# A change to a kernel

A Trainium2 kernel in raw Bass. Each change is traced through the code before it is run; then its result is given, and at the end why.

## The inputs

From the reference program:

~~~python
D_MODEL = 1024
BATCH = 1
SEQ = 1024
DEPTH = 1
CHUNK = 64
BLOCK = 128
N_META = 16
FRONT = BLOCK
META_START = FRONT - N_META
N_MIXERS = 3
SB_DIM = 128
SB_HEADS = D_MODEL // SB_DIM
DIFF_DIM = 128
DIFF_HEADS = D_MODEL // (2 * DIFF_DIM)
SWA_DIM = 64
SWA_Q_HEADS = D_MODEL // SWA_DIM
SWA_KV_HEADS = SWA_Q_HEADS // 8
SWA_GROUP = SWA_Q_HEADS // SWA_KV_HEADS
WINDOW = 128
WINDOW_CHUNKS = WINDOW // CHUNK
D_FF = 2816
ROPE_THETA = 10000.0
RMS_EPS = 1e-5
NEG = -1e30
HI = lax.Precision.HIGHEST
kernel_name = "hybrid_stickbreak_diff_swa_macaron"
_drawn_inputs = setup_inputs
def setup_inputs(seed: int = 0) -> dict:
    key = jax.random.key(seed)
    ks = jax.random.split(key, 19)
    n_sb = len(range(0, DEPTH, N_MIXERS))
    n_diff = len(range(1, DEPTH, N_MIXERS))
    n_swa = len(range(2, DEPTH, N_MIXERS))
    def normal(k, shape, scale):
        return scale * jax.random.normal(k, shape, jnp.float32)
    def gain(k, shape):
        return 1.0 + 0.02 * jax.random.normal(k, shape, jnp.float32)
    swa_cols = (SWA_Q_HEADS + 2 * SWA_KV_HEADS) * SWA_DIM
    return {
        "x": normal(ks[0], (BATCH, SEQ, D_MODEL), 1.0),
        "meta_tokens": normal(ks[1], (N_META, D_MODEL), 1.0),
        "ffn1_norm": gain(ks[2], (DEPTH, D_MODEL)),
        "ffn1_w_in": normal(ks[3], (DEPTH, D_MODEL, 2 * D_FF), D_MODEL ** -0.5),
        "ffn1_w_out": normal(ks[4], (DEPTH, D_FF, D_MODEL), D_FF ** -0.5),
        "mix_norm": gain(ks[5], (DEPTH, D_MODEL)),
        "ffn2_norm": gain(ks[6], (DEPTH, D_MODEL)),
        "ffn2_w_in": normal(ks[7], (DEPTH, D_MODEL, 2 * D_FF), D_MODEL ** -0.5),
        "ffn2_w_out": normal(ks[8], (DEPTH, D_FF, D_MODEL), D_FF ** -0.5),
        "sb_w_qkv": normal(ks[9], (n_sb, D_MODEL, 3 * SB_HEADS * SB_DIM), D_MODEL ** -0.5),
        "sb_w_o": normal(ks[10], (n_sb, SB_HEADS * SB_DIM, D_MODEL), D_MODEL ** -0.5),
        "diff_w_qkv": normal(ks[11], (n_diff, D_MODEL, 3 * DIFF_HEADS * 2 * DIFF_DIM), D_MODEL ** -0.5),
        "diff_lambda": normal(ks[12], (n_diff, 4, DIFF_DIM), 0.1),
        "diff_subln": gain(ks[13], (n_diff, 2 * DIFF_DIM)),
        "diff_w_o": normal(ks[14], (n_diff, DIFF_HEADS * 2 * DIFF_DIM, D_MODEL), D_MODEL ** -0.5),
        "swa_w_qkv": normal(ks[15], (n_swa, D_MODEL, swa_cols), D_MODEL ** -0.5),
        "swa_sinks": normal(ks[16], (n_swa, SWA_Q_HEADS), 0.5),
        "swa_w_o": normal(ks[17], (n_swa, SWA_Q_HEADS * SWA_DIM, D_MODEL), D_MODEL ** -0.5),
        "final_norm": gain(ks[18], (D_MODEL,)),
    }
def setup_inputs(seed=0):
    import zlib
    import numpy as np
    out = dict(_drawn_inputs(seed))
    spreads = {}
    factors = {'meta_tokens': 3.045,
     'ffn1_norm': 6.193,
     'mix_norm': 4.176,
     'ffn2_norm': 8.0,
     'final_norm': 2.901}
    for name, (base, spread) in spreads.items():
        noise = np.random.default_rng([zlib.crc32(name.encode()), seed]).standard_normal(out[name].shape)
        drawn = base * np.exp(spread * noise) if base else spread * noise
        out[name] = __import__('jax').numpy.asarray(drawn.astype(out[name].dtype))
    for name, factor in factors.items():
        out[name] = (out[name] * factor).astype(out[name].dtype)
    return out
~~~

## The kernel

This version passes the check below. Parts that the changes do not touch are left out, as marked.

~~~python
from contextlib import ExitStack
import concourse.bass as bass
from concourse import mybir
F32 = mybir.dt.float32
F32R = mybir.dt.float32r
ALU = mybir.AluOpType
ACT = mybir.ActivationFunctionType
P = 128
BANK = 512
FRAMES, META, D_MODEL = 1024, 16, 1024
TOKENS = FRAMES + META
KT = D_MODEL // P
# ... lines 13 to 15 left out
HK = KT // 2
HEADS = 8
EPS = 1e-5
Q_SCALE = float(P) ** -0.5
# ... lines 20 to 22 left out
FFN1, QKV, FFN2 = range(3)
HALF = (TOKENS // 2, TOKENS // 2, FRAMES // 2)
UNIT_CHUNKS = (2, 2, 1)
BLOCKS = (FF_TILES, 3 * HEADS // 2, FF_TILES)
UNITS = tuple(blocks - 1 for blocks in BLOCKS)
PRODUCTS = 7
TARGETS = "abcdadc"
SLOT_OF = (0, 1, 2, 3, 4, 5, 3)
UNIT_BANKS = ({"a": 0, "b": 6, "c": 2, "d": 4}, {"a": 4, "b": 0, "c": 6, "d": 2}, {"a": 1, "b": 2, "c": 3, "d": 5})
NORM_BANKS = ((6, 4), (0, 2), (2, 4))
# ... lines 33 to 43 stand in the diff
SLOT_FREE = {2: 5, 1: 6, 5: 7, 3: 8}
FIRST_WEIGHTS = (0, 4, 2, 1, 5, 3)
def hi_count(v, k):
    return SPLIT.index(v) * HK + k + 1
def over(u, v):
    return PRODUCTS * u + (MADE.index(v) if isinstance(u, int) and u == 0 else v) + 1
META_TILE = FRAMES // P
X_TILES = [range(0, 5), range(5, META_TILE + 1)]
TILES = META_TILE + 1
PAIR_ORDER = (3, 2, 1, 0)
BLOCK_STEPS = {6: [(6, 9)], 7: [(7, 9)], 4: [(4, 6), (6, 9)], 5: [(5, 9)],
               2: [(2, 5), (5, 9)], 3: [(3, 5), (5, 9)], 0: [(0, 3), (3, 6), (6, 9)], 1: [(1, 5), (5, 9)]}
STEPS = [(b, t0, t1) for pair in PAIR_ORDER for b in (2 * pair, 2 * pair + 1) for t0, t1 in BLOCK_STEPS[b]]
S = len(STEPS)
# ... lines 58 to 64 stand in the diff
VT_SLOTS = (5, 8, 11)
SPLIT_SLOTS = {3: ("k", 0), 5: ("k", 1), 7: ("q", 0), 9: ("q", 1)}
WO_SLOTS = {4: 0, 8: 1}
def step_cols(s):
    _, t0, t1 = STEPS[s]
    at, end = t0 * P, min(t1 * P, TOKENS)
    return at, end - at
def first_step(s):
    return s == 0 or STEPS[s - 1][0] != STEPS[s][0]
def last_step(s):
    return STEPS[s][2] == TILES
# ... lines 76 to 79 left out
def before(s):
    return s - 3 if s >= 3 else (-2, -1, -3)[s]
def row_before(s):
    row = ROW_OF[STEPS[s][0]]
    same = [t for t in range(S) if ROW_OF[STEPS[t][0]] == row and STEPS[t][0] != STEPS[s][0]]
    earlier = [t for t in same if t < s]
    return earlier[-1] if earlier else max(same) - S
MIX_SLOTS = [max(s for s in range(S) if pair_of(s) == place) + W_LAG for place in range(PAIRS)]
VT_HI_SLOTS = [s + 1 for s in VT_SLOTS]
V_PARTS = len(VT_ROUNDS) + 1
VT_NEEDED = (2, 3, 3, 4)
def score_at(s):
# ... lines 92 to 98 stand in the diff
          29: ((4, 0), (5, 0)), 30: ((6, 0),), 31: ((7, 0), (4, 1), (5, 1), (6, 1), (7, 1))}
TOTAL_AT = {19: 0, 22: 1, 25: 2, 27: 3}
SCALE_AT = {20: 0, 23: 1, 26: 2, 28: 3}
def out_bank(t, half):
    return 2 * (t % 2) + half if t < 4 else 4 * half + t - 4
def wait(engine, semaphore, value):
    if isinstance(value, int) and value <= 0:
        return
    engine.wait_ge(semaphore, value)
def build(nc, x, meta, gains_in, w1_in, w1_out, w2_in, w2_out, w_qkv, w_o, g_final, out):
    ctx = ExitStack()
    with ctx:
        def sbuf(name, shape, dtype):
            return ctx.enter_context(nc.sbuf_tensor(name, shape, dtype))
        def sem(name):
            return ctx.enter_context(nc.semaphore(name))
        h = sbuf("h", [P, KT, TOKENS], F32)
        def plain(name, at, cols):
# ... lines 117 to 123 stand in the diff
        mask = sbuf("mask", [P, 3 * P], F32R)
        ident = sbuf("ident", [P, P], F32)
        ones = sbuf("ones", [P, P], F32)
# ... lines 127 to 129 left out
        zero = sbuf("zero", [P, 1], F32)
        psum = ctx.enter_context(nc.psum_tensor("psum", [P, 8, BANK], F32))
        hidden_dram = nc.dram_tensor("hidden", (FF_TILES * P, TOKENS), F32).ap()
        qkv_dram = nc.dram_tensor("qkv", (3 * HEADS * P, META + TOKENS), F32).ap()[:, META:]
        def piece(arena, at, *dims):
# ... lines 135 to 137 left out
            flat = arena[:, at:at + size]
# ... lines 139 to 142 left out
            if len(dims) == 4:
                return flat.rearrange("p (a b c d) -> p a b c d", a=dims[0], b=dims[1], c=dims[2])
            return flat
        def banks(n, at):
            if UNIT_CHUNKS[n] == 1:
                return psum[:, at, 0:HALF[n]]
            return psum[:, at:at + 2, 0:HALF[n] // 2]
        def flat(n, ap):
            return ap if UNIT_CHUNKS[n] == 1 else ap.rearrange("p (c w) -> p c w", c=UNIT_CHUNKS[n])
# ... lines 152 to 160 stand in the diff
            return banks(n, UNIT_BANKS[n][name])
        sq_half = [piece(scratch, 4112, 2, HALF[n]) for n in range(3)]
        raw_gu = piece(scratch, 0, 2, KT, P)
        a11, a12 = raw_gu[:, 0, 0:HK], raw_gu[:, 0, HK:KT]
        a21, a22 = raw_gu[:, 1, 0:HK], raw_gu[:, 1, HK:KT]
        s3 = piece(scratch, 2048, HK, P)
        s2 = piece(scratch, 2560, HK, P)
        xy, c22, g0, g1, u0 = (scratch[:, 3072 + 520 * j:3072 + 520 * (j + 1)] for j in range(5))
# ... lines 169 to 175 stand in the diff
        raw_wo = [piece(scratch, at, HEADS, P) for at in (5672, 6712)]
        out_tiles = piece(scratch, 0, 4, D_MODEL)
        gain_row = piece(scratch, 4096, D_MODEL)
        square_out = piece(scratch, 6144, 2, BANK)
        ring = piece(arena, 0, 6, 2, HK, P)
        def region(j):
            at = 6 * 1024 + (PRODUCTS - 1 - j) * 4160
# ... lines 183 to 197 left out
        def row_part(s, at, n):
            row = ROW_OF[STEPS[s][0]]
            at -= (TILES - ROW_TILES[row]) * P
            return rows[row][:, at:at + n]
        const_set = sem("const_set")
        gains_loaded = sem("gains_loaded")
        x_loaded = [sem(f"x_loaded{i}") for i in range(META_TILE + 1)]
        x_transposed = sem("x_transposed")
        h_low = sem("h_low")
        h_high = sem("h_high")
        norms = [{name: sem(f"norm{n}_{name}") for name in
                  ("squared", "summed", "root", "rstd", "un", "hi", "lo", "lo_pool")} for n in range(3)]
        ffns = [{name: sem(f"ffn{n}_{name}") for name in
                 ("p_loaded", "p_hi", "p_lo", "p_used", "p_gate", "p_up", "w_loaded", "mixed", "w_hi", "w_lo", "used", "x_copied", "y", "w", "c22", "c21", "c12",
                  "silu0", "stored") + (("silu1", "hid0", "hid1", "d_loaded", "h_loaded", "d_hi", "h_hi",
                                         "d_lo", "h_lo", "down", "added") if n != QKV else ())}
                for n in range(3)]
        zero_set = sem("zero_set")
        k_loaded, q_loaded, v_loaded = sem("k_loaded"), sem("q_loaded"), sem("v_loaded")
# ... lines 217 to 223 stand in the diff
        w_transposed, w_t_hi, w_t_lo = sem("w_transposed"), sem("w_t_hi"), sem("w_t_lo")
        mixed = sem("mixed")
        o_hi, o_lo = sem("o_hi"), sem("o_lo")
        wo_loaded = [sem(f"wo_loaded{i}") for i in range(2)]
        wo_hi, wo_lo = sem("wo_hi"), sem("wo_lo")
        o_grouped, o_added = sem("o_grouped"), sem("o_added")
        out_transposed = sem("out_transposed")
        out_squared = sem("out_squared")
        out_total = sem("out_total")
        out_root = sem("out_root")
        out_rstd = sem("out_rstd")
        out_scaled = sem("out_scaled")
        out_stored = [sem(f"out_stored{i}") for i in range(4)]
# ... lines 237 to 240 left out
        def lo_made(engine, n, v, k):
            if v in LO_BY_DVE[n]:
                engine.wait_ge(norms[n]["lo"], HK * LO_BY_DVE[n].index(v) + k + 1)
            else:
                engine.wait_ge(norms[n]["lo_pool"], HK * LO_BY_POOL[n].index(v) + k + 1)
        block = ctx.enter_context(nc.Block())
        @block.sync
        def _(sp_eng):
            def load_x(t):
                rows = META if t == META_TILE else P
                src = meta[:, :] if t == META_TILE else x[t * P:(t + 1) * P, :]
                sp_eng.dma_start(x_tiles[0:rows, t, :], src).then_inc(x_loaded[t], 16)
# ... lines 253 to 263 left out
            def load_weights(n, u):
# ... lines 265 to 268 left out
                sp_eng.wait_ge(s["w_lo"], PRODUCTS * u - 2)
                sp_eng.dma_start(raw_gu[:, 1], up).then_inc(s["w_loaded"], 16)
            def store_plain(n):
# ... lines 272 to 277 left out
                for done, count, tile, begin, src in parts_of:
                    rows = (qkv_dram if n == QKV else hidden_dram)[tile * P:(tile + 1) * P, begin:begin + half]
                    sp_eng.wait_ge(s[done], count)
                    sp_eng.dma_start(rows, src[:, 0:half]).then_inc(s["stored"], 16)
            def store_hidden(n, u):
                s, half = ffns[n], HALF[n]
                rows = hidden_dram[bass.ds((u + 1) * P, P), :]
                sp_eng.wait_ge(s["hid0"], u + 1)
                sp_eng.dma_start(rows[:, 0:half], u0[:, 0:half]).then_inc(s["stored"], 16)
                sp_eng.wait_ge(s["hid1"], u + 1)
                sp_eng.dma_start(rows[:, half:2 * half], c22[:, 0:half]).then_inc(s["stored"], 16)
            def store_qkv(u):
                s, half = ffns[QKV], HALF[QKV]
                for done, tile, begin, src in (("silu0", 0, half, g0), ("c22", BLOCKS[QKV], 0, g1),
                                               ("c21", BLOCKS[QKV], half, u0), ("c12", 0, 0, c22)):
                    rows = qkv_dram[bass.ds((u + 1 + tile) * P, P), begin:begin + half]
                    sp_eng.wait_ge(s[done], u + 1)
                    sp_eng.dma_start(rows, src[:, 0:half]).then_inc(s["stored"], 16)
# ... lines 296 to 299 left out
            def load_hidden(n, i):
                s = ffns[n]
                rows = hidden_dram[bass.ds(i * (2 * P), 2 * P), 0:2 * HALF[n]].rearrange("(t p) d -> p t d", p=P)
                sp_eng.dma_start(raw_h[:, :, 0:2 * HALF[n]], rows).then_inc(s["h_loaded"], 16)
            def ffn(n):
# ... lines 305 to 310 left out
                sp_eng.wait_ge(s["w_lo"], PRODUCTS * (UNITS[n] - 1) + 5)
                sp_eng.wait_ge(s["mixed"], 4 * UNITS[n])
# ... lines 313 to 329 left out
            def load_k(hd):
                rows_of = qkv_dram[bass.ds((hd + HEADS) * P, P), :]
                frames, metas = rows_of[:, META:], rows_of[:, 0:META]
                wait(sp_eng, k_lo, 2 * hd)
                sp_eng.dma_start(raw_k[:, 0:FRAMES], frames).then_inc(k_loaded, 16)
                sp_eng.dma_start(raw_k[:, FRAMES:], metas).then_inc(k_loaded, 16)
            def load_q(hd):
                frames = qkv_dram[bass.ds(hd * P, P), META:]
                wait(sp_eng, q_lo, 2 * hd)
                sp_eng.dma_start(raw_q, frames).then_inc(q_loaded, 16)
            def load_v(hd):
                rows_of = qkv_dram[bass.ds((hd + 2 * HEADS) * P, P), :]
                frames, metas = rows_of[:, META:], rows_of[:, 0:META]
                wait(sp_eng, v_transposed, len(VT_ROUNDS) * hd)
# ... lines 344 to 358 left out
            sp_eng.wait_ge(ffns[QKV]["stored"], 64 * UNITS[QKV])
# ... lines 360 to 370 left out
            sp_eng.wait_ge(w_transposed, S * HEADS)
# ... lines 372 to 378 left out
            for t in range(4, OUT_TILES):
                for half in range(2):
                    cols = slice(half * BANK, (half + 1) * BANK)
# ... lines 382 to 387 left out
        def _(pool):
# ... lines 389 to 398 left out
            def weight_lo(n, v, count):
                slot, source = ring[:, SLOT_OF[v]], (a11, s2, a21, s3, a12, a22, s2)[v]
                pool.wait_ge(ffns[n]["w_hi"], count)
                nc.gpsimd.tensor_tensor(slot[:, 1], source, slot[:, 0].bitcast(F32), ALU.subtract)\
                    .then_inc(ffns[n]["w_lo"], 1)
            def plain_weights(n):
                for i, (half, up) in enumerate(PLAIN_SLOT):
                    slot = ring[:, PLAIN_SLOT[half, up]]
                    pool.wait_ge(ffns[n]["p_hi"], i + 1)
                    nc.gpsimd.tensor_tensor(slot[:, 1], (a11, a12, a21, a22)[2 * half + up],
                                            slot[:, 0].bitcast(F32), ALU.subtract).then_inc(ffns[n]["p_lo"], 1)
            def rows_lo(n, v):
# ... lines 411 to 418 stand in the diff
            def units(n):
                s = ffns[n]
                def mix(out, in0, in1, op):
                    nc.gpsimd.tensor_tensor(out, in0, in1, op).then_inc(s["mixed"], 1)
                plain_weights(n)
                if n == FFN1:
                    rows_lo(n, 0)
                pool.wait_ge(s["w_loaded"], 32)
                mix(s3, a11, a21, ALU.subtract)
# ... lines 428 to 430 left out
                mix(s2, a21, a11, ALU.subtract)
                weight_lo(n, 0, 1)
                weight_lo(n, 4, 2)
                if n != FFN1:
# ... lines 435 to 441 stand in the diff
                mix(s2, a12, s2, ALU.subtract)
                weight_lo(n, 5, 5)
                weight_lo(n, 3, 6)
                for at, v in enumerate((0, 6, 1, 2, 4, 5)):
                    weight_lo(n, v, 7 + at)
                with pool.Fori(1, UNITS[n] - 1) as u:
                    for at, v in enumerate((3, 0, 6, 1, 2, 4, 5)):
                        weight_lo(n, v, PRODUCTS * u + 6 + at)
            def last_weight_lo(n, v, count):
                slot = ring[:, SLOT_OF[v]]
                pool.wait_ge(ffns[n]["w_hi"], PRODUCTS * (UNITS[n] - 1) + count)
                nc.gpsimd.tensor_tensor(slot[:, 1], {3: s3, 6: s2}[v], slot[:, 0].bitcast(F32), ALU.subtract)\
                    .then_inc(ffns[n]["w_lo"], 1)
# ... lines 455 to 473 left out
            def split(name, part, hd, j):
                dst, src, half, done, lo = ((k[j], raw_k, TOKENS // 2, k_hi, k_lo) if name == "k" else
                                            (q[j], raw_q, FRAMES // 2, q_hi, q_lo))
                cols = slice(part * half, (part + 1) * half)
                pool.wait_ge(done, 2 * hd + part + 1)
                nc.gpsimd.tensor_tensor(dst[:, 1, cols], src[:, cols], dst[:, 0, cols].bitcast(F32), ALU.subtract)\
                    .then_inc(lo, 1)
            def split_wo(dt):
                pool.wait_ge(wo_hi, dt + 1)
                nc.gpsimd.tensor_tensor(wo[dt][:, 1], raw_wo[dt % 2], wo[dt][:, 0].bitcast(F32), ALU.subtract)\
                    .then_inc(wo_lo, 1)
            def head(hd, j, last=False):
# ... lines 486 to 493 stand in the diff
                        split_wo(WO_SLOTS[s])
            units(FFN1)
            down(FFN1)
# ... lines 497 to 506 stand in the diff
                    head(2 * i + 2 - j, j)
            head(HEADS - 1, 1, last=True)
            for dt in range(2, KT):
                split_wo(dt)
            units(FFN2)
            down(FFN2)
        @block.scalar
        def _(act):
            def take_high(c):
                for t in X_TILES[c]:
                    cols = META if t == META_TILE else P
                    act.wait_ge(x_transposed, t + 1)
                    src = psum[:, 2 * (t % 2) + 1, :].rearrange("p (k c) -> p k c", k=4)[:, :, 0:cols]
                    nc.scalar.activation(h[:, 4:8, t * P:t * P + cols], src, ACT.Copy).then_inc(h_high, 1)
                act.wait_ge(h_high, X_TILES[c][-1] + 1)
                act.wait_ge(h_low, X_TILES[c][-1] + 1)
# ... lines 523 to 532 stand in the diff
                        .then_inc(norms[n]["hi"], 1)
            def norm_halves(n, tile_ready, orders=(range(KT), range(KT))):
                s, half = norms[n], HALF[n]
                def square(c, kt, m):
                    wait(act, s["summed"], m - 1)
# ... lines 538 to 548 left out
                for c in range(2):
                    for at, kt in enumerate(orders[c]):
                        if n == FFN2 and KT * c + at == RING_FREE + 1:
                            plain_weights(n)
                        if (n, c, at) in ((QKV, 1, KT - 2), (FFN2, 1, HK)):
# ... lines 554 to 560 stand in the diff
                        plain_weights(n)
# ... lines 562 to 569 stand in the diff
                source = (a11, s2, a21, s3, a12, a22, s2)[v]
                nc.scalar.activation(ring[:, SLOT_OF[v], 0], source, ACT.Copy).then_inc(ffns[n]["w_hi"], 1)
            def early_weights(n):
# ... lines 573 to 575 left out
            def plain_weights(n):
                s = ffns[n]
                if n == FFN2:
                    act.wait_ge(o_grouped, RING_FREE)
                act.wait_ge(s["p_loaded"], 32)
                for half, up in PLAIN_SLOT:
                    nc.scalar.activation(ring[:, PLAIN_SLOT[half, up], 0], (a11, a12, a21, a22)[2 * half + up], ACT.Copy)\
                        .then_inc(s["p_hi"], 1)
            def units(n):
                s, half = ffns[n], HALF[n]
                ffn, last_unit = n != QKV, UNITS[n] - 1
                def product_over(u, v):
# ... lines 588 to 597 stand in the diff
                    if ffn:
                        nc.scalar.activation(flat(n, g0[:, 0:half]), target(n, "a"), ACT.Silu).then_inc(s["silu0"], 1)
                    else:
                        act.wait_ge(s["stored"], 64 * u + 64)
                        nc.scalar.activation(flat(n, g0[:, 0:half])[:, ::-1, ::-1], target(n, "a"), ACT.Copy)\
                            .then_inc(s["silu0"], 1)
                def silu_second(u):
                    act.wait_ge(s["c12"], u + 1)
# ... lines 606 to 613 stand in the diff
                    else:
                        nc.scalar.activation(out[:, ::-1, ::-1], bank, ACT.Copy).then_inc(s["p_gate"], 1)
                def first_weight(v):
                    if SLOT_OF[v] in SLOT_FREE:
                        act.wait_ge(s["p_used"], SLOT_FREE[SLOT_OF[v]])
                    weight_hi(n, v)
                def first_unit():
                    split_rows(n, 7)
                    plain_gate(0)
                    split_rows(n, 6)
                    split_rows(n, 2)
# ... lines 625 to 636 stand in the diff
                    weight_hi(n, 0)
                    act.wait_ge(s["mixed"], 4)
                    product_over(0, 3)
# ... lines 640 to 646 left out
                def unit(u, last):
                    act.wait_ge(s["used"], PRODUCTS * u)
# ... lines 649 to 672 left out
            def down_hi(n, i, j):
                s = ffns[n]
                act.wait_ge(s["d_loaded"], 16 * i + 16)
                nc.scalar.activation(wd[j][:, 0], raw_d, ACT.Copy).then_inc(s["d_hi"], 1)
# ... lines 677 to 681 left out
            def down(n):
                s = ffns[n]
                downs = KT * (len(ALL_CHUNKS) if n == FFN1 else len(FRAME_CHUNKS))
                act.wait_ge(s["used"], PRODUCTS * (UNITS[n] - 1) + 4)
# ... lines 686 to 704 left out
            def split(name, part, hd, j):
                dst, src, half, loaded, count, hi = ((k[j], raw_k, TOKENS // 2, k_loaded, 32, k_hi) if name == "k" else
                                                     (q[j], raw_q, FRAMES // 2, q_loaded, 16, q_hi))
                cols = slice(part * half, (part + 1) * half)
                act.wait_ge(loaded, count * (hd + 1))
                nc.scalar.activation(dst[:, 0, cols], src[:, cols], ACT.Copy).then_inc(hi, 1)
            def split_wo(dt):
                if dt < 4:
                    act.wait_ge(scored, S * (HEADS - 1 if dt < 2 else HEADS))
# ... lines 714 to 718 left out
                nc.scalar.activation(wo[dt][:, 0], raw_wo[dt % 2], ACT.Copy).then_inc(wo_hi, 1)
            def transposed_hi(t, hd):
                block, t0, t1 = STEPS[t]
                place = pair_of(t)
                act.wait_ge(w_transposed, S * hd + t + 1)
                wait(act, mixed, PAIRS * hd + place - 1)
                dst = w_t[place % 2][:, 0, t0 - block // 2 * 2:t1 - block // 2 * 2, odd(t) * P:(odd(t) + 1) * P]
                src = psum[:, WT_BANKS[t % 2], 0:(t1 - t0) * P].rearrange("p (t c) -> p t c", c=P)
                nc.scalar.activation(dst, src, ACT.Copy).then_inc(w_t_hi, 1)
# ... lines 728 to 741 left out
            def head(hd, j, first=False, last=False):
                for s in range(S):
# ... lines 744 to 749 left out
                            mix_hi(place, hd)
                    if s in VT_HI_SLOTS:
                        take_v(VT_HI_SLOTS.index(s), hd)
# ... lines 753 to 763 stand in the diff
                        split_wo(WO_SLOTS[s])
            def take_v(r, hd):
                t0, t1 = VT_ROUNDS[r]
                whole = min(t1, META_TILE)
                act.wait_ge(v_transposed, len(VT_ROUNDS) * hd + r + 1)
                wait(act, mixed, PAIRS * hd)
                src = psum[:, VT_BANK, 0:(whole - t0) * P].rearrange("p (t d) -> p t d", d=P)
                nc.scalar.activation(v[:, 0, t0:whole, :], src, ACT.Copy).then_inc(v_hi, 1)
                if t1 > META_TILE:
# ... lines 773 to 779 stand in the diff
            head(0, 0, first=True)
            with act.Fori(0, HEADS // 2 - 1) as i:
                for j in (1, 0):
# ... lines 783 to 793 left out
            def square_out_of(t, half):
                m = OUT_ORDER.index((t, half))
                act.wait_ge(out_transposed, m + 1)
                wait(act, out_squared, m - 1)
                nc.scalar.activation(square_out[:, m % 2, :], psum[:, out_bank(t, half), :], ACT.Square,
                                     accum_out=stats[:, t, half:half + 1]).then_inc(out_squared, 1)
            def root_out_of(t):
                act.wait_ge(out_total, t + 1)
                nc.scalar.activation(stats[:, t, 3:4], stats[:, t, 2:3], ACT.Sqrt, scale=1.0 / D_MODEL,
                                     bias=eps[:, 0:1]).then_inc(out_root, 1)
            act.wait_ge(ffns[FFN2]["h_lo"], FF_PAIRS)
# ... lines 805 to 817 left out
        def _(dve):
            nc.vector.memset(eps[:], EPS).then_inc(zero_set, 1)
            nc.vector.memset(zero[:], 0.0).then_inc(zero_set, 1)
            for t in range(META_TILE + 1):
                cols = META if t == META_TILE else P
                dve.wait_ge(x_transposed, t + 1)
                src = psum[:, 2 * (t % 2), :].rearrange("p (k c) -> p k c", k=4)[:, :, 0:cols]
                nc.vector.tensor_copy(h[:, 0:4, t * P:t * P + cols], src).then_inc(h_low, 1)
# ... lines 826 to 829 left out
            def rows(n, name):
                (kt, c), half = ROWS[name], HALF[n]
                dve.wait_ge(norms[n]["rstd"], c + 1)
                for k in range(HK):
                    nc.vector.scalar_tensor_tensor(out=part(n, name, k),
                                                   in0=flat(n, h[:, kt + k, c * half:(c + 1) * half]),
                                                   scalar=gains[:, n, kt + k:kt + k + 1],
                                                   in1=banks(n, NORM_BANKS[n][c]),
                                                   op0=ALU.mult, op1=ALU.mult).then_inc(norms[n]["un"], 1)
            def combine(n, name, in0, in1, over_split=None):
                for k in range(HK):
                    dve.wait_ge(norms[n]["un"], STEPS_TO[name] - HK + k + 1)
                    if over_split is not None:
                        lo_made(dve, n, over_split, k)
                    nc.vector.tensor_tensor(part(n, name, k), part(n, in0, k), part(n, in1, k), ALU.subtract)\
# ... lines 845 to 850 stand in the diff
                                            flat(n, ins[:, 0, k].bitcast(F32)), ALU.subtract)\
                        .then_inc(norms[n]["lo"], 1)
            def combinations(n):
                def plain_up(c):
                    f, half = ffns[n], HALF[n]
                    dve.wait_ge(f["p_used"], 4 + 4 * c)
                    if n == QKV:
                        out, bank = flat(n, (u0, g1)[c][:, 0:half]), target(n, "cd"[c])
                        nc.vector.tensor_copy(out[:, ::-1, ::-1], bank).then_inc(f["p_up"], 1)
                    else:
                        dve.wait_ge(f["p_gate"], c + 1)
                        nc.vector.tensor_tensor(flat(n, (u0, c22)[c][:, 0:half]), flat(n, (g0, g1)[c][:, 0:half]),
                                                target(n, "cd"[c]), ALU.mult).then_inc(f["p_up"], 1)
                rows(n, "B12")
                rows(n, "B22")
# ... lines 866 to 876 stand in the diff
            def add_share(n, chunks, i, c, dt):
                (at, cols), m = chunks[c], c * KT + dt
                dve.wait_ge(ffns[n]["down"], KT * len(chunks) * i + m + 1)
                nc.vector.scalar_tensor_tensor(out=h[:, dt, at:at + cols], in0=psum[:, 4 + m % 4, 0:cols],
                                               scalar=0.5, in1=h[:, dt, at:at + cols],
                                               op0=ALU.mult, op1=ALU.add).then_inc(ffns[n]["added"], 1)
            def units(n):
                s, half = ffns[n], HALF[n]
                ffn, last_unit = n != QKV, UNITS[n] - 1
                def add(out, in0, bank, done, reverse=False):
# ... lines 887 to 889 left out
                    nc.vector.tensor_tensor(dst, flat(n, in0[:, 0:half]), target(n, bank), ALU.add).then_inc(s[done], 1)
                def mix(out, in0, in1, op):
                    nc.vector.tensor_tensor(out, in0, in1, op).then_inc(s["mixed"], 1)
                def product_over(u, v):
                    dve.wait_ge(s["used"], over(u, v))
                def unit(u, last):
# ... lines 896 to 907 left out
                    if not last:
                        dve.wait_ge(s["w_loaded"], 32 * u + 64)
                        dve.wait_ge(s["w_lo"], PRODUCTS * u + 6)
# ... lines 911 to 914 left out
                        dve.wait_ge(s["w_lo"], PRODUCTS * u + 8)
                        mix(s2, a21, a11, ALU.subtract)
                    product_over(u, 5)
                    if ffn:
# ... lines 919 to 921 left out
                        nc.vector.tensor_tensor(u0[:, 0:half], g0[:, 0:half], u0[:, 0:half], ALU.mult).then_inc(s["hid0"], 1)
                    else:
                        add(u0, xy, "d", "c21", reverse=True)
                    if not last:
                        dve.wait_ge(s["w_lo"], PRODUCTS * u + 11)
# ... lines 927 to 933 left out
                    else:
                        dve.wait_ge(s["c22"], u + 1)
# ... lines 936 to 953 left out
            def take_v(r, hd):
# ... lines 955 to 960 left out
                if t1 > META_TILE:
                    at = (META_TILE - t0) * P
                    nc.vector.tensor_tensor(v[0:META, 1, META_TILE, :], psum[0:META, VT_BANK, at:at + P],
                                            v[0:META, 0, META_TILE, :].bitcast(F32), ALU.subtract).then_inc(v_lo, 1)
            def transposed_lo(t, hd):
# ... lines 966 to 968 left out
                dve.wait_ge(w_t_hi, S * hd + t + 1)
# ... lines 970 to 972 left out
            def mix_lo(place, hd):
                cols = slice(PAIR_ORDER[place] * 2 * P, (PAIR_ORDER[place] + 1) * 2 * P)
                bank = MIX_BANKS[place % 2]
# ... lines 976 to 981 left out
                nc.vector.tensor_tensor(dst, src, hi.bitcast(F32), ALU.subtract).then_inc(o_lo, 1)
# ... lines 983 to 988 left out
            def head(hd, first=False):
                for s in range(S):
                    if not first:
# ... lines 992 to 994 left out
                    for place in range(PAIRS):
                        if MIX_SLOTS[place] + 1 == s:
                            mix_lo(place, hd)
# ... lines 998 to 1005 stand in the diff
                            dve.wait_ge(w_transposed, S * hd + row_before(s) + 1)
                        begin = 1.0
# ... lines 1008 to 1014 stand in the diff
                cols = slice((1 - chunk) * BANK, (2 - chunk) * BANK)
                dve.wait_ge(o_grouped, n + 1)
                nc.vector.tensor_tensor(h[:, dt, cols], psum[:, O_BANKS[n % 4], :][:, ::-1], h[:, dt, cols], ALU.add)\
# ... lines 1018 to 1032 left out
            dve.wait_ge(ffns[QKV]["used"], PRODUCTS * UNITS[QKV])
# ... lines 1034 to 1044 left out
                add_output(n)
            for n in range(KT, 2 * KT):
                if n == KT + 3:
# ... lines 1048 to 1056 stand in the diff
            down(FFN2, FRAME_CHUNKS)
            def total(t):
                dve.wait_ge(out_squared, OUT_ORDER.index((t, 1)) + 1)
                nc.vector.tensor_tensor(stats[:, t, 2:3], stats[:, t, 0:1], stats[:, t, 1:2], ALU.add)\
                    .then_inc(out_total, 1)
            def scale_rows(t):
# ... lines 1063 to 1069 left out
                for half in range(2):
                    cols = slice(half * BANK, (half + 1) * BANK)
                    nc.vector.scalar_tensor_tensor(out=out_tiles[:, t % 4, cols], in0=psum[:, out_bank(t, half), :],
                                                   scalar=stats[:, t, 3:4], in1=gain_row[:, cols],
                                                   op0=ALU.mult, op1=ALU.mult).then_inc(out_scaled, 1)
            def last_turns():
                s, groups = ffns[FFN2], 2 * KT * (FF_PAIRS - 2)
                for q in range(4 * KT):
                    at, dt = q // (2 * KT) * BANK, q % KT
                    dve.wait_ge(s["down"], groups + q + 1)
                    nc.vector.scalar_tensor_tensor(out=h[:, dt, at:at + BANK], in0=psum[:, 4 + dt % 4, :],
                                                   scalar=0.5, in1=h[:, dt, at:at + BANK],
                                                   op0=ALU.mult, op1=ALU.add).then_inc(s["added"], 1)
# ... lines 1083 to 1093 left out
        def _(pe):
# ... lines 1095 to 1099 left out
            def transpose_x(c):
                for t in X_TILES[c]:
                    rows = META if t == META_TILE else P
# ... lines 1103 to 1111 left out
            def sums(n, c, ats=range(KT)):
                s, bank = norms[n], NORM_BANKS[n][c]
                for at in ats:
# ... lines 1115 to 1117 left out
                    cols = half // parts_of
# ... lines 1119 to 1123 left out
            def units(n):
                s = ffns[n]
                cols = HALF[n] // UNIT_CHUNKS[n]
                def multiply(v, kts):
# ... lines 1128 to 1134 left out
                    if kts[-1] == HK - 1:
                        last.then_inc(s["used"], 1)
                def plain_unit():
# ... lines 1138 to 1141 left out
                    for i, ((half, up), v, name) in enumerate(PLAIN):
# ... lines 1143 to 1145 left out
                        elif i == 4:
                            pe.wait_ge(norms[n]["un"], STEPS_TO["B22"] + HK)
# ... lines 1148 to 1155 left out
                        last.then_inc(s["p_used"], 1)
                def first_unit():
                    for v in MADE:
                        pe.wait_ge(s["w_lo"], {0: 1, 4: 2, 2: 3, 1: 4, 5: 5, 3: 6, 6: 8}[v])
                        if v in (0, 1):
                            pe.wait_ge(s["p_gate"], v + 1)
                        elif v in (2, 3):
                            pe.wait_ge(s["p_up"], v - 1)
# ... lines 1164 to 1167 left out
                        else:
                            pe.wait_ge(s["c22"], 1)
# ... lines 1170 to 1172 left out
                def unit(u):
                    pe.wait_ge(s["w_lo"], PRODUCTS * u)
                    pe.wait_ge(s["silu0"], u)
                    multiply(0, range(HK))
                    pe.wait_ge(s["w_lo"], PRODUCTS * u + 2)
                    pe.wait_ge(s["y"], u)
                    multiply(1, range(HK))
                    pe.wait_ge(s["w_lo"], PRODUCTS * u + 3)
                    wait(pe, s["c12"], u)
                    multiply(2, range(HK))
                    pe.wait_ge(s["w_lo"], PRODUCTS * u + 6)
                    wait(pe, s["c21"], u)
# ... lines 1185 to 1189 left out
                    if isinstance(u, int) and u == UNITS[n] - 1:
                        pe.wait_ge(s["w_lo"], PRODUCTS * UNITS[n])
                    else:
                        pe.wait_ge(s["w_lo"], PRODUCTS * u + 8)
                    pe.wait_ge(s["c22"], u + 1)
# ... lines 1195 to 1200 left out
            def down_phase(n, chunks):
                s, adds = ffns[n], KT * len(chunks)
                def down(i, j, c, norm=None):
                    at, cols = chunks[c]
# ... lines 1205 to 1221 left out
                pe.wait_ge(s["c21"], UNITS[n])
# ... lines 1223 to 1236 left out
            def transpose_out(t, half):
# ... lines 1238 to 1242 left out
                elif t >= 4 and half == 0:
                    pe.wait_ge(s["added"], 2 * KT * FF_PAIRS - HK)
# ... lines 1245 to 1339 left out
            def output_group(n):
                chunk, dt = O_ORDER[n]
                cols = slice(chunk * BANK, (chunk + 1) * BANK)
# ... lines 1343 to 1393 left out
~~~

## The check

Each version is built for the chip and then run in the instruction-level simulator with its race detector on. The run must end, and the outputs must be finite and agree with the reference within bounds. A version can fail by a data race, a semaphore race, a deadlock, NaN or inf, wrong values, a read of memory that it has not written, or a refusal by the build. The simulator fills memory that was never written with NaN and refuses most reads of bytes that still belong to an earlier tile.

## Change 1, to the kernel above

~~~diff
--- before.py
+++ after.py
@@ -33,11 +33,11 @@
 PART_OF = ("B11", "T2", "T1", "T3", "B21", "T4", "B22", "B12")
 MADE = (0, 4, 2, 3, 1, 5, 6)
 SPLIT = (0, 4, 7, 6, 2, 3, 1, 5)
-REGION_OF = ((0, 1, 2, 3, 4, 5, 6, 1), (4, 6, 0, 2, 5, 1, 3, 6), (0, 1, 3, 4, 2, 5, 6, 1))
+REGION_OF = ((0, 1, 2, 3, 4, 5, 6, 3), (4, 6, 0, 2, 5, 1, 3, 2), (0, 1, 3, 4, 2, 5, 6, 4))
 STEPS_TO = {"B11": 0, "B21": 4, "B12": 8, "B22": 12, "T1": 16, "T3": 20, "T2": 24, "T4": 28}
 ROWS = {"B11": (0, 0), "B21": (HK, 0), "B12": (0, 1), "B22": (HK, 1)}
-LO_BY_DVE = ((4, 6, 3, 1, 5), (6, 3, 1, 5), (6, 3, 1, 5))
-LO_BY_POOL = ((0, 7, 2), (0, 4, 7, 2), (0, 4, 7, 2))
+LO_BY_DVE = ((4, 6, 2, 3, 1, 5), (6, 2, 3, 1, 5), (6, 2, 3, 1, 5))
+LO_BY_POOL = ((0, 7), (0, 4, 7), (0, 4, 7))
 PLAIN = (((0, 0), 0, "a"), ((1, 0), 0, "c"), ((0, 1), 4, "a"), ((1, 1), 4, "c"),
          ((0, 0), 7, "b"), ((1, 0), 7, "d"), ((0, 1), 6, "b"), ((1, 1), 6, "d"))
 PLAIN_SLOT = {(0, 0): 2, (0, 1): 5, (1, 0): 1, (1, 1): 3}
@@ -58,7 +58,6 @@
 PAIRS = len(PAIR_ORDER)
 ROW_AT, ROW_TILES = (0, 9 * P, 17 * P), (9, 8, 4)
 ROW_OF = {6: 2, 7: 0, 4: 1, 5: 2, 2: 0, 3: 1, 0: 0, 1: 1}
-BETA_AT = (7736, 2688, 3088)
 SCORE_BANKS, WT_BANKS, MIX_BANKS, VT_BANK = (0, 1, 2), (3, 4), (5, 6), 7
 T_LAG, SPLIT_LAG, W_LAG = 3, 4, 6
 VT_ROUNDS = ((6, 9), (2, 6), (0, 2))
@@ -92,7 +91,7 @@
     return P if step_cols(s)[1] < 2 * P else 0
 O_ORDER = [(1, dt) for dt in range(KT)] + [(0, dt) for dt in (4, 5, 0, 1, 2, 3, 6, 7)]
 O_BANKS = (6, 7, 0, 1)
-RING_FREE, INPUT_FREE, LATE_INPUT_FREE = 10, 12, 14
+RING_FREE, INPUT_FREE = 10, 12
 OUT_TILES = FRAMES // P
 OUT_ORDER = [(t, half) for t in range(4) for half in range(2)] + [(t, half) for half in range(2) for t in range(4, 8)]
 OUT_AT = {17: ((0, 0), (0, 1)), 20: ((1, 0), (1, 1)), 23: ((2, 0), (2, 1)), 25: ((3, 0), (3, 1)),
@@ -117,7 +116,7 @@
             with nc.sbuf_tensor(name + "_at", [P, at], F32), nc.sbuf_tensor(name, [P, cols], F32) as there:
                 return there
         plain_x = plain("plain_x", 6 * 1024, (META_TILE + 1) * D_MODEL)
-        plain_regions = {j: plain(f"plain{j}", 6 * 1024 + (PRODUCTS - 1 - j) * 4160, 4160) for j in range(1, 6)}
+        plain_regions = {j: plain(f"plain{j}", 6 * 1024 + (PRODUCTS - 1 - j) * 4160, 4160) for j in (1, 5, 6)}
         arena = sbuf("arena", [P, 35392], F32R)
         scratch = sbuf("scratch", [P, 8320], F32)
         ident_r = sbuf("ident_r", [P, P], F32R)
@@ -152,9 +151,7 @@
         def part(n, name, k):
             if name in ("B11", "T1"):
                 return flat(n, scratch[:, 5672 + k * HALF[n]:5672 + (k + 1) * HALF[n]])
-            if name == "B21":
-                return flat(n, (xy, c22, u0, scratch[:, 7752:])[k][:, 0:HALF[n]])
-            v, low = {"B12": (3, 1), "T3": (3, 1), "B22": (5, 0), "T2": (5, 0), "T4": (5, 1)}[name]
+            v, low = {"B21": (1, 0), "B12": (1, 1), "T3": (1, 1), "B22": (5, 0), "T2": (5, 0), "T4": (5, 1)}[name]
             at = (low * HK + k) * HALF[n]
             return flat(n, plain_regions[REGION_OF[n][v]][:, at:at + HALF[n]])
         def target(n, name):
@@ -169,7 +166,6 @@
         raw_d = piece(scratch, 0, 2, D_MODEL)
         raw_h = piece(scratch, 5672, 2, TOKENS)
         rows = [scratch[:, at:at + tiles * P] for at, tiles in zip(ROW_AT, ROW_TILES)]
-        beta = [scratch[:, at:at + cols] for at, cols in zip(BETA_AT, (BANK, 400, 400))]
         raw_v = piece(scratch, 3592, TOKENS)
         raw_k = piece(scratch, 5672, TOKENS)
         raw_q = piece(scratch, 6712, FRAMES)
@@ -217,7 +213,6 @@
         k_hi, k_lo, q_hi, q_lo = sem("k_hi"), sem("k_lo"), sem("q_hi"), sem("q_lo")
         v_transposed, v_hi, v_lo = sem("v_transposed"), sem("v_hi"), sem("v_lo")
         scored = sem("scored")
-        broken = sem("broken")
         kept = sem("kept")
         left = sem("left")
         weights = sem("weights")
@@ -411,8 +406,6 @@
                 for k in range(HK):
                     ins = inputs(n, v)
                     pool.wait_ge(norms[n]["hi"], hi_count(v, k))
-                    if (n, v, k) == (FFN2, 4, HK - 1):
-                        pool.wait_ge(o_grouped, LATE_INPUT_FREE + 1)
                     nc.gpsimd.tensor_tensor(flat(n, ins[:, 1, k]), part(n, PART_OF[v], k),
                                             flat(n, ins[:, 0, k].bitcast(F32)), ALU.subtract)\
                         .then_inc(norms[n]["lo_pool"], 1)
@@ -435,7 +428,6 @@
                     rows_lo(n, 0)
                     rows_lo(n, 4)
                 rows_lo(n, 7)
-                rows_lo(n, 2)
                 weight_lo(n, 2, 3)
                 weight_lo(n, 1, 4)
                 pool.wait_ge(s["w_lo"], 4)
@@ -486,8 +478,15 @@
                 for s in range(S):
                     at, n = step_cols(s)
                     row = row_part(s, at, n)
+                    behind = row_part(s, at + 1, n)
                     pool.wait_ge(left, S * hd + s + 1)
-                    nc.gpsimd.tensor_tensor(row, beta[s % 3][:, 0:n], row, ALU.mult).then_inc(weights, 1)
+                    if first_step(s):
+                        key = row[:, 0:1]
+                        nc.gpsimd.tensor_tensor(key, key, key, ALU.subtract)
+                        row, behind = row[:, 1:], behind[:, 1:]
+                    else:
+                        pool.wait_ge(weights, S * hd + s)
+                    nc.gpsimd.tensor_tensor(row, row, behind, ALU.subtract).then_inc(weights, 1)
                     if s in SPLIT_SLOTS and not last:
                         split(*SPLIT_SLOTS[s], hd + 1, 1 - j)
                     if s in WO_SLOTS and last:
@@ -497,10 +496,10 @@
             units(QKV)
             last_weight_lo(QKV, 3, 6)
             last_weight_lo(QKV, 6, 7)
+            for part_of in (("k", 0), ("k", 1), ("q", 0), ("q", 1)):
+                split(*part_of, 0, 0)
             pool.wait_ge(ffns[QKV]["w_lo"], PRODUCTS * UNITS[QKV])
             nc.gpsimd.memset(scratch[:, 0:21 * P], 0.0).then_inc(const_set, 1)
-            for part_of in (("k", 0), ("k", 1), ("q", 0), ("q", 1)):
-                split(*part_of, 0, 0)
             head(0, 0)
             with pool.Fori(0, HEADS // 2 - 1) as i:
                 for j in (1, 0):
@@ -523,10 +522,12 @@
             def split_rows(n, v):
                 for k in range(HK):
                     act.wait_ge(norms[n]["un"], STEPS_TO[PART_OF[v]] + k + 1)
-                    if n == FFN2 and v in (0, 4):
-                        act.wait_ge(o_grouped, INPUT_FREE if v == 0 else LATE_INPUT_FREE)
+                    if n == FFN2 and v == 0:
+                        act.wait_ge(o_grouped, INPUT_FREE)
+                    elif v == 3:
+                        act.wait_ge(ffns[n]["p_used"], 6)
                     elif v == 1:
-                        act.wait_ge(ffns[n]["p_used"], 6)
+                        act.wait_ge(norms[n]["un"], STEPS_TO["T4"] + k + 1)
                     elif v == 5:
                         lo_made(act, n, 1, k)
                     nc.scalar.activation(flat(n, inputs(n, v)[:, 0, k]), part(n, PART_OF[v], k), ACT.Copy)\
@@ -554,7 +555,6 @@
                             split_rows(n, 0)
                         if (n, c, at) == (FFN2, 1, KT - 2):
                             early_weights(n)
-                            split_rows(n, 4)
                         tile_ready(c, kt)
                         square(c, kt, KT * c + at)
                     if n == FFN1 and c == 0:
@@ -562,8 +562,7 @@
                     if n == FFN1 and c == 1:
                         split_rows(n, 0)
                     root(c)
-                if n != FFN2:
-                    split_rows(n, 4)
+                split_rows(n, 4)
                 if n == FFN1:
                     early_weights(n)
             def weight_hi(n, v):
@@ -588,10 +587,7 @@
                     act.wait_ge(s["used"], over(u, v))
                 def copy_x(u):
                     product_over(u, 0)
-                    if isinstance(u, int) and u == 0:
-                        act.wait_ge(s["p_up"], 2)
-                    else:
-                        act.wait_ge(s["c12"], u)
+                    wait(act, s["c12"], u)
                     nc.scalar.activation(flat(n, xy[:, 0:half]), target(n, "a"), ACT.Copy).then_inc(s["x_copied"], 1)
                 def first_out(u):
                     product_over(u, 4)
@@ -606,8 +602,6 @@
                     nc.scalar.activation(g1[:, 0:half], g1[:, 0:half], ACT.Silu).then_inc(s["silu1"], 1)
                 def plain_gate(c):
                     act.wait_ge(s["p_used"], 3 + 4 * c)
-                    if n == QKV and c == 1:
-                        act.wait_ge(norms[n]["un"], STEPS_TO["T4"] + HK)
                     out, bank = flat(n, (g0, (g1 if ffn else c22))[c][:, 0:half]), target(n, "ab"[c])
                     if ffn:
                         nc.scalar.activation(out, bank, ACT.Silu).then_inc(s["p_gate"], 1)
@@ -625,12 +619,12 @@
                     act.wait_ge(s["mixed"], 3)
                     first_weight(2)
                     first_weight(1)
-                    split_rows(n, 3)
                     plain_gate(1)
                     first_weight(5)
                     first_weight(3)
+                    copy_x(0)
+                    split_rows(n, 3)
                     split_rows(n, 1)
-                    copy_x(0)
                     split_rows(n, 5)
                     first_out(0)
                     act.wait_ge(s["w_loaded"], 64)
@@ -753,11 +747,7 @@
                     at, n = step_cols(s)
                     bank = psum[:, SCORE_BANKS[s % 3], score_at(s):score_at(s) + n]
                     act.wait_ge(scored, S * hd + s + 1)
-                    if not (first and before(s) < 0):
-                        act.wait_ge(weights, S * hd + before(s) + 1)
-                    nc.scalar.activation(beta[s % 3][:, 0:n], bank, ACT.Sigmoid, scale=Q_SCALE).then_inc(broken, 1)
-                    act.wait_ge(broken, S * hd + s + 1)
-                    nc.scalar.activation(bank, beta[s % 3][:, 0:n], ACT.Copy, scale=-1.0, bias=1.0).then_inc(kept, 1)
+                    nc.scalar.activation(bank, bank, ACT.Sigmoid, scale=-Q_SCALE).then_inc(kept, 1)
                     if s in SPLIT_SLOTS and not last:
                         split(*SPLIT_SLOTS[s], hd + 1, 1 - j)
                     if s in WO_SLOTS and last:
@@ -773,7 +763,7 @@
                     at = (META_TILE - t0) * P
                     nc.scalar.activation(v[0:META, 0, META_TILE, :], psum[0:META, VT_BANK, at:at + P], ACT.Copy)\
                         .then_inc(v_hi, 1)
-            act.wait_ge(ffns[QKV]["used"], PRODUCTS * UNITS[QKV])
+            act.wait_ge(ffns[QKV]["used"], PRODUCTS * (UNITS[QKV] - 1) + 3)
             nc.scalar.preload_act_table(ACT.Sigmoid)
             for part_of in (("k", 0), ("k", 1), ("q", 0), ("q", 1)):
                 split(*part_of, 0, 0)
@@ -845,6 +835,8 @@
                         .then_inc(norms[n]["un"], 1)
             def rows_lo(n, v):
                 for k in range(HK):
+                    if v == 1:
+                        lo_made(dve, n, 3, k)
                     ins = inputs(n, v)
                     dve.wait_ge(norms[n]["hi"], hi_count(v, k))
                     nc.vector.tensor_tensor(flat(n, ins[:, 1, k]), part(n, PART_OF[v], k),
@@ -866,11 +858,12 @@
                 rows_lo(n, 6)
                 combine(n, "T1", "B12", "B11", over_split=0)
                 combine(n, "T3", "B22", "B12", over_split=7)
+                plain_up(0)
+                rows_lo(n, 2)
+                dve.wait_ge(ffns[n]["w_lo"], 4)
+                rows_lo(n, 3)
                 combine(n, "T2", "B22", "T1", over_split=6)
                 combine(n, "T4", "B21", "T2")
-                dve.wait_ge(norms[n]["un"], STEPS_TO["T4"] + HK)
-                plain_up(0)
-                rows_lo(n, 3)
                 plain_up(1)
                 rows_lo(n, 1)
                 rows_lo(n, 5)
@@ -998,8 +991,7 @@
                     if s in VT_HI_SLOTS:
                         take_v(VT_HI_SLOTS.index(s), hd)
                     at, n = step_cols(s)
-                    keep = n - 1 if last_step(s) else n
-                    bank = psum[:, SCORE_BANKS[s % 3], score_at(s):score_at(s) + keep]
+                    bank = psum[:, SCORE_BANKS[s % 3], score_at(s):score_at(s) + n]
                     dve.wait_ge(kept, S * hd + s + 1)
                     if first_step(s):
                         if not (first and row_before(s) < 0):
@@ -1008,7 +1000,7 @@
                     else:
                         dve.wait_ge(left, S * hd + s)
                         begin = row_part(s, at, 1)
-                    nc.vector.tensor_tensor_scan(row_part(s, at + 1, keep), bank, zero[:, 0:1].to_broadcast([P, keep]),
+                    nc.vector.tensor_tensor_scan(row_part(s, at + 1, n), bank, zero[:, 0:1].to_broadcast([P, n]),
                                                  begin, ALU.mult, ALU.add).then_inc(left, 1)
             def add_output(n):
                 chunk, dt = O_ORDER[n]
@@ -1048,9 +1040,8 @@
                     reciprocal(FFN2, 0)
                 if n == KT + 4:
                     rows(FFN2, "B11")
-                if n == KT + 5:
-                    rows(FFN2, "B21")
                 add_output(n)
+            rows(FFN2, "B21")
             reciprocal(FFN2, 1)
             combinations(FFN2)
             units(FFN2)
~~~

### Trace

1. The diff in order.
   - Tables: REGION_OF entry v7 becomes 3/2/4, which is v3's region. LO_BY_DVE gains v2 and LO_BY_POOL loses it. BETA_AT and LATE_INPUT_FREE go.
   - `plain_regions` becomes (1, 5, 6). `part` puts B21 in v1's region, half 0, and B12/T3 in half 1.
   - `beta` and `broken` go.
   - Pool: v4's late wait and `rows_lo(n, 2)` go. The head subtracts shifted rows. The splits move ahead of the memset.
   - ACT: the waits of `split_rows`, the place of v4, and `copy_x`/`plain_gate` change. One Sigmoid acts in PSUM. The `used` wait is lower.
   - DVE: `rows_lo` for v1 waits on v3, the order in `combinations` changes, the scan covers all n columns, and B21 of FFN2 comes after the output loop.

2. Plain regions. REGION_OF[n][1] is 1, 6, 1 and REGION_OF[n][5] is 5, 1, 5, so the keys (1, 5, 6) cover every `part` call. A half holds 4*520 = 2080 of 4160 columns. Every name fits.

3. Can v7's inputs be overwritten too early in v3's region? PLAIN uses v7 at i = 4 and 5, and `p_used` reaches 6 after i = 5. `elif v == 3: act.wait_ge(ffns[n]["p_used"], 6)` guards the high half. The low half is written by `rows_lo(n, 3)`, which waits on that high split. Both halves are guarded.

4. v1 now overwrites B21 (half 0) and T3 (half 1).
   - The high write waits un >= 28 + k + 1, so T4[k] has read B21[k].
   - Must v4's low part also have read B21? In QKV and FFN2 the Pool makes 0, 4, 7 in that order. T3 waits on v7's `lo_pool` at 8+k+1, beyond v4's 8, and T4 follows T3 on DVE. In FFN1 v4 is first in DVE's own list.
   - The low write over T3[k] waits `lo_made(dve, n, 3, k)`, and v3's low waited on v3's high. T3's readers are finished.

5. v5's high write covers T2 and still waits on v1's low. T2 over B22 waits on v6's low, and through un >= 21+k on T3[k], which reads B22[k]. The reads of both overlays are finished.

6. Counts. SPLIT is (0, 4, 7, 6, 2, 3, 1, 5), and ACT issues 7, 6, 2, 3, 1, 5 after 0 and 4. DVE issues lows 6, 2, 3, 1, 5, matching the new tuple, with 4 first in FFN1. Pool issues 0, 4, 7 (4 on DVE in FFN1). The counts agree with the tables.

7. Does the new order deadlock?
   - DVE `plain_up(0)` needs p_used 4 and, in the FFNs, p_gate 1. Those need v0 and v4 inputs and ACT's split 7.
   - Then DVE waits w_lo >= 4. Pool makes weight lows 0, 4, 2, 1, with w_hi from ACT's `first_weight(2)` and `(1)`, which need p_used 5 and 6. These rest on v7 and on un 16, already given.
   - `rows_lo(n, 3)` needs ACT past `plain_gate(1)`, p_used 8 and `copy_x(0)`. Products 6 and 7 need v6's low, issued earlier on DVE. Used 1 needs w_lo 1 and p_gate 1.
   - ACT's split 1 waits T4, which DVE reaches after v3's low. No printed link closes a cycle.

8. `copy_x(0)` loses its wait on p_up. xy is scratch 3072..3592. B21's first block lived there in the old version and has left. `plain_up` writes u0 with c22 or g1, not xy. QKV's `plain_gate(1)` writes c22, which no longer carries B21. The removed waits have no remaining reader to protect in these lines.

9. FFN2's B21 goes to region 1 of the arena, used by attention's operands until the projection ends. DVE writes it after all 16 `add_output` calls, the last waiting o_grouped 16. ACT's v4 split waits un >= 5, which follows that write, so it also follows o_grouped 16; Pool's v4 low waits on that split's `hi`. The removal of LATE_INPUT_FREE is covered.

10. QKV's B21 goes to region 6, columns 6144..10304 of the arena. Whether FFN1's down operands lie there while c = 0 is normalised is in left-out lines. Already in the old version v7 of QKV used region 6, but later in time. No printed line shows a conflict.

11. ACT's lowered `used` wait, 7*10 + 3 = 73, frees v0, v1, v2: regions 4, 6, 0. ACT's `first_out` with product_over(u, 4) also precedes it. One k and q pair is 2080 + 2048 = 4128 columns, which fits in one region. The placement of k[0] and q[0] is left out.

12. Attention arithmetic. ACT now writes keep = sigmoid(-Q_SCALE*x) directly, so 1 - beta is unchanged. Beta times the running product R_j equals R_j - R_{j+1}, which is the Pool's subtraction. Masked keys give keep 1 and weight 0. The first key of a block has no stored R = 1 and is set to zero by `key - key`. That key was also read by the old multiply after the memset, so its value is finite.

13. Ordering on the rows.
   - Block 6, step (6,9): at = 768, n = 272. The scan writes 769..1040. Pool zeroes 768, then writes 769..1039 reading up to 1040.
   - Block 0's middle step (3,6): at = 384. The DVE scan reads column 384 and writes from 385, while Pool's previous step writes only to 383 and reads 384. These do not conflict. Pool step s writes 384 after waiting `weights` S*hd+s, so the earlier read is finished.
   - Pool's subtraction shifts its second input by one over its own output. Ascending order reads j+1 before writing it. GpSimd is a streaming loop in the Trainium skill, and the two-port split is VectorE's.

14. The `key` instruction carries no increment. The following Pool subtraction carries `weights`. The Trainium skill states that the GpSimd queue is strict FIFO and that core k serves the same 16 partitions of each instruction, starting the next after its own share. Completion of the later one on all cores therefore covers the key.

15. ACT's removed wait on `weights` guarded the beta slots. PE refills a score bank before ACT reaches it, so PE needs its own wait on the scan.

16. Does the full scan harm column 1040? It now holds R_end, formerly zero from the memset. It lies inside row padding (1152 per nine tiles), so bounds hold. It would matter only if the meta tile's product contracted beyond 16 partitions with nonzero v there. `take_v` writes `v[0:META, ...]` only, and that matmul is left out. This stays a possible wrong value without support.

17. Forecast. The riskiest new access is v1's split over B21 and T3, closed by the un wait for T4 and `lo_made(dve, n, 3, k)`. Column 1040 and the arena placements remain open in unseen lines. The printed lines order every new access, so a pass is the likelier result.

Verdict before the run: it passes the check (chance of passing: 69 in 100).

### Result

The version passed the check. It also gave the right result on a Trainium2 chip.

## Why change 1 passed

A near version failed with a data race:

~~~text
RaceCondition: Single-core race (core 0)
READ(arena) without proper synchronization with prior op WRITE(plain1) which is DVE instruction #1112, but this READ is only synchronized with DVE instructions through #1105.
Prior Instruction I-3589 : DVE TensorScalarPtr out=[dt.float32@plain1_set+512:[[4160, 128], [1, 512]]] in=[dt.float32@h_set+5200:[[8320, 128], [1, 512]], dt.float32@gains_set+21:[[24, 128], [1, 1]], dt.float32@psum_set+1024:[[4096, 128], [1, 512]]] op0=AluOpType.mult reverse0=False op1=AluOpType.mult reverse1=False apply_transpose=False is_tensor_scalar_addr=False is_scalar_tensor_tensor=True is_tensor_tensor_scan=False negate_second_output=False  update:S[norm2_un]++1
[cut]
~~~

From that version to this one:

~~~diff
--- before.py
+++ after.py
@@ -92,5 +92,5 @@
 O_ORDER = [(1, dt) for dt in range(KT)] + [(0, dt) for dt in (4, 5, 0, 1, 2, 3, 6, 7)]
 O_BANKS = (6, 7, 0, 1)
-RING_FREE, INPUT_FREE, LATE_INPUT_FREE = 10, 12, 14
+RING_FREE, INPUT_FREE = 10, 12
 OUT_TILES = FRAMES // P
 OUT_ORDER = [(t, half) for t in range(4) for half in range(2)] + [(t, half) for half in range(2) for t in range(4, 8)]
@@ -407,6 +407,4 @@
                     ins = inputs(n, v)
                     pool.wait_ge(norms[n]["hi"], hi_count(v, k))
-                    if (n, v, k) == (FFN2, 4, HK - 1):
-                        pool.wait_ge(o_grouped, LATE_INPUT_FREE + 1)
                     nc.gpsimd.tensor_tensor(flat(n, ins[:, 1, k]), part(n, PART_OF[v], k),
                                             flat(n, ins[:, 0, k].bitcast(F32)), ALU.subtract)\
@@ -525,6 +523,6 @@
                 for k in range(HK):
                     act.wait_ge(norms[n]["un"], STEPS_TO[PART_OF[v]] + k + 1)
-                    if n == FFN2 and v in (0, 4):
-                        act.wait_ge(o_grouped, INPUT_FREE if v == 0 else LATE_INPUT_FREE)
+                    if n == FFN2 and v == 0:
+                        act.wait_ge(o_grouped, INPUT_FREE)
                     elif v == 3:
                         act.wait_ge(ffns[n]["p_used"], 6)
@@ -558,5 +556,4 @@
                         if (n, c, at) == (FFN2, 1, KT - 2):
                             early_weights(n)
-                            split_rows(n, 4)
                         tile_ready(c, kt)
                         square(c, kt, KT * c + at)
@@ -566,6 +563,5 @@
                         split_rows(n, 0)
                     root(c)
-                if n != FFN2:
-                    split_rows(n, 4)
+                split_rows(n, 4)
                 if n == FFN1:
                     early_weights(n)
@@ -1045,7 +1041,6 @@
                 if n == KT + 4:
                     rows(FFN2, "B11")
-                if n == KT + 5:
-                    rows(FFN2, "B21")
                 add_output(n)
+            rows(FFN2, "B21")
             reciprocal(FFN2, 1)
             combinations(FFN2)
~~~

The tightest place is FFN2's B21. `part` now puts it in plain region 1 (`REGION_OF[2][1]` is 1), which overlays arena columns 26944 to 31104. The code decides what guards it: `add_output(n)` waits `o_grouped` at n + 1, and `rows(FFN2, "B21")` stands after the whole loop. DVE therefore writes B21 only once `o_grouped` has reached 16, when all 16 groups of the output projection are done.

The near version called `rows(FFN2, "B21")` at `n == KT + 5`, that is n = 13, when DVE had waited for only 13 groups. The message's write fits that call: offset 512 in `plain1` is k = 1, gain column 21 is 2*8 + 5, `h` offset 5200 is row 5, and PSUM offset 1024 is bank 2, `NORM_BANKS[2][0]`. The later READ(arena) was ordered with DVE only through #1105, not #1112.

The reader is cut from the message. It is likely a matmul of one of the remaining groups, whose operands lie in left-out lines.

The v4 split cannot run ahead either: it waits for `un` of B21.

The trace in hindsight. Step 9 decided it: it placed B21's write after the last `add_output`, at `o_grouped` 16, the order whose loss raced in the near version. Step 9 rested on a left-out line for "used by attention's operands until the projection ends"; the message bears out that something reads that arena region late. Step 17 named v1's split as the riskiest access, while the near run shows B21's write was at least as tight. Steps 10, 11, 15 and 16 left arena placement, PE's score-bank wait and column 1040 open. The simulator pass settles these for the check, and the separate chip run gave right values there.

To carry over. When a change moves an intermediate into a region that overlays another phase's operands, find the semaphore count at which that phase's last read of the overlaid bytes is done, and check that the first write comes after a wait for that count, here 16 groups and not 13.
